# A change to a kernel

A Trainium2 kernel in raw Bass. Each change is traced through the code before it is run; then its result is given, and at the end why.

## The inputs

From the reference program:

~~~python
D_MODEL = 1024
BATCH = 1
SEQ = 256
DEPTH = 2
N_HEADS = 16
N_KV_HEADS = 4
HEAD_DIM = D_MODEL // N_HEADS
KV_GROUP = N_HEADS // N_KV_HEADS
QKV_DIM = (N_HEADS + 2 * N_KV_HEADS) * HEAD_DIM
SCALE = HEAD_DIM ** -0.5
GRID_W = 64
ROPE_THETA = 10000.0
ROPE_AXIS_DIM = HEAD_DIM // 2
Q_BLOCK = 128
WINDOW = 128
N_MIXERS = 2
N_REL_BUCKETS = 32
REL_MAX_DIST = 128
N_GROUPS = 4
EXPERTS_PER_GROUP = 4
N_EXPERTS = N_GROUPS * EXPERTS_PER_GROUP
TOP_K_IN_GROUP = 2
D_EXPERT = D_MODEL // 2
NORM_EPS = 1e-6
NEG_INF = -1e30
kernel_name = 'hybrid_axial_window_gqa_hier_moe_encoder'
_drawn_inputs = setup_inputs
def setup_inputs(seed: int = 0) -> dict:
    key = jax.random.key(seed)
    ks = jax.random.split(key, 16)
    f32 = jnp.float32
    nrm = lambda k, shape, scale: jax.random.normal(k, shape, f32) * scale
    return {
        'x': nrm(ks[0], (BATCH, SEQ, D_MODEL), 1.0),
        'ln_mix': 1.0 + nrm(ks[1], (DEPTH, D_MODEL), 0.02),
        'w_qkv': nrm(ks[2], (DEPTH, D_MODEL, QKV_DIM), D_MODEL ** -0.5),
        'q_norm': 1.0 + nrm(ks[3], (DEPTH, HEAD_DIM), 0.02),
        'k_norm': 1.0 + nrm(ks[4], (DEPTH, HEAD_DIM), 0.02),
        'w_o': nrm(ks[5], (DEPTH, N_HEADS * HEAD_DIM, D_MODEL), (N_HEADS * HEAD_DIM) ** -0.5),
        'rel_bias': nrm(ks[6], (N_HEADS, N_REL_BUCKETS), 0.5),
        'sinks': nrm(ks[7], (DEPTH // N_MIXERS, N_HEADS), 0.5),
        'ln_ffn': 1.0 + nrm(ks[8], (DEPTH, D_MODEL), 0.02),
        'w_group': nrm(ks[9], (DEPTH, D_MODEL, N_GROUPS), D_MODEL ** -0.5),
        'w_expert': nrm(ks[10], (DEPTH, D_MODEL, N_EXPERTS), D_MODEL ** -0.5),
        'w1': nrm(ks[11], (DEPTH, N_EXPERTS, D_MODEL, D_EXPERT), D_MODEL ** -0.5),
        'w3': nrm(ks[12], (DEPTH, N_EXPERTS, D_MODEL, D_EXPERT), D_MODEL ** -0.5),
        'w2': nrm(ks[13], (DEPTH, N_EXPERTS, D_EXPERT, D_MODEL), D_EXPERT ** -0.5),
    }
def setup_inputs(seed=0):
    import zlib
    import numpy as np
    out = dict(_drawn_inputs(seed))
    spreads = {}
    factors = {'ln_mix': 8.0, 'q_norm': 3.485, 'k_norm': 8.0, 'sinks': 8.0}
    for name, (base, spread) in spreads.items():
        noise = np.random.default_rng([zlib.crc32(name.encode()), seed]).standard_normal(out[name].shape)
        drawn = base * np.exp(spread * noise) if base else spread * noise
        out[name] = __import__('jax').numpy.asarray(drawn.astype(out[name].dtype))
    for name, factor in factors.items():
        out[name] = (out[name] * factor).astype(out[name].dtype)
    return out
~~~

## The kernel

This version passes the check below. Parts that the changes do not touch are left out, as marked.

~~~python
from contextlib import ExitStack
import concourse.bass as bass
import numpy as np
from concourse import mybir
F32 = mybir.dt.float32
I32 = mybir.dt.int32
ALU = mybir.AluOpType
ACT = mybir.ActivationFunctionType
AX = mybir.AxisListType.X
P = 128
D = 1024
SEQ = 256
TT = SEQ // P
KB = D // P
DEPTH = 2
HEADS, KV_HEADS, HD = 16, 4, 64
NQ, NKV = HEADS * HD, KV_HEADS * HD
SCALE = HD ** -0.5
EPS = 1e-6
NEG = -1e30
WINDOW = 128
BUCKETS = 32
GROUPS, PER_GROUP = 4, 4
# ... lines 24 to 27 left out
SLOTS = 32
ROUNDS = P // SLOTS
QUARTERS = 4
UNIT = 4096
LOGITS = GROUPS + EXPERTS
REL = 2 * SEQ
STEPS = 2 * TT
SLICES = 2 * STEPS
DUOS = 2 * SLICES
def shape_constants():
    i = np.arange(P)
    ident = np.eye(P, dtype=np.float32)
    before = (i[:, None] < i[None, :]).astype(np.float32)
    slot = np.broadcast_to(np.arange(SLOTS, dtype=np.float32), (P, SLOTS))
    place_no = slot + np.float32(1.0)
    group = np.broadcast_to(np.arange(EXPERTS, dtype=np.float32) // PER_GROUP, (P, EXPERTS))
    half = HD // 4
# ... lines 45 to 52 left out
    nb = BUCKETS // 2
# ... lines 54 to 61 left out
def encoder(nc, x, ln_mix, w_qkv, q_norm, k_norm, w_o, rel_bias, sinks, ln_ffn, w_group, w_expert,
            w1, w3, w2, table, spread, out):
    with ExitStack() as ctx:
        def sb(name, shape, dt=F32):
            return ctx.enter_context(nc.sbuf_tensor(name, shape, dt))
        def sem(name):
            return ctx.enter_context(nc.semaphore(name))
        x_sb = sb("x_sb", [P, TT, D])
        ring = sb("ring", [P, 6, UNIT])
        attw = sb("attw", [P, 5, UNIT])
        work = sb("work", [P, UNIT])
        TABLE = table.shape[1]
        consts = sb("consts", [P, TABLE])
        ones = sb("ones", [P, P])
        ropet = sb("ropet", [P, 2, 2, TT, HD])
        wr = sb("wr", [P, KB, LOGITS])
# ... lines 78 to 84 stand in the diff
        ps = ctx.enter_context(nc.psum_tensor("ps", [P, 8, 512], F32))
        bias_dram = nc.dram_tensor("bias_rows", (HEADS, REL), F32, kind="Internal").ap()
        o = 0
        ident, o = consts[:, o:o + P], o + P
        flip, o = consts[:, o:o + P], o + P
        before, o = consts[:, o:o + P], o + P
# ... lines 91 to 103 left out
        wo = attw[:, 3:5, :].rearrange("p u f -> p (u f)").rearrange("p (b f) -> p b f", b=KB)
        def odd_w13(which, kh):
            return w13_view(attw[:, 2 * which + kh, :])
        def odd_w2(kh):
            return ring_w2(1) if kh else w2_view(attw[:, 4, :])
        vv = attw[:, 0, 0:512].rearrange("p (t c) -> p t c", t=TT)
# ... lines 110 to 124 stand in the diff
        rel_rows = work[0:HEADS, 128:128 + BUCKETS]
        rel_t = posm[0:BUCKETS + 1, 0, :]
        xg = work[:, 0:2048].rearrange("p (k c) -> p k c", k=KB)
# ... lines 128 to 130 left out
        ropet_flat = ropet.rearrange("p w c t d -> p (w c t d)")
        pg = ropet_flat[:, 0:256].rearrange("p (t e s) -> p t e s", t=TT, e=PER_GROUP)
        pc = ropet_flat[:, 256:384].rearrange("p (t e s) -> p t e s", t=TT, e=2)
# ... lines 134 to 143 stand in the diff
        wkv_landed = [sem(f"wkv_landed{kh}") for kh in range(2)]
        wq_landed = [sem(f"wq_landed{a}") for a in range(2)]
        wo_landed = sem("wo_landed")
        even_landed = [sem(f"even_landed{u}") for u in range(5)]
        odd_landed = [sem(f"odd_landed{u}") for u in range(5)]
        last_landed = sem("last_landed")
        bias_written, out_written = sem("bias_written"), sem("out_written")
# ... lines 151 to 159 stand in the diff
        wo_done, attn_added = sem("wo_done"), sem("attn_added")
        logits_done, exp_in, exp_out, sel_ready = sem("logits_done"), sem("exp_in"), sem("exp_out"), sem("sel_ready")
# ... lines 162 to 185 left out
        extra = [MoeSems(f"x{L}_", 1) for L in range(DEPTH)]
        extra_landed = [sem(f"extra_landed{L}") for L in range(DEPTH)]
        SMALL = 16 * 5
        first_banks = (6, 7, 5, 4)
# ... lines 190 to 195 stand in the diff
        block = ctx.enter_context(nc.Block())
        @block.sync
        def _(sp):
            def load_wqkv(L, u):
                c = (NQ, 0, 512)[u]
                src = w_qkv[L].rearrange("(k p) f -> p k f", p=P)[:, :, c:c + 512]
                if u == 0:
                    for kh in range(2):
                        sp.dma_start(wqkv[u][:, 4 * kh:4 * kh + 4, :], src[:, 4 * kh:4 * kh + 4, :]).then_inc(wkv_landed[kh], 16)
                else:
                    sp.dma_start(wqkv[u], src).then_inc(wq_landed[u - 1], 16)
            def load_wo(L, a):
                wov = w_o[L].rearrange("(a c j d) f -> c d a j f", a=2, c=2, j=4)
                for c in range(2):
                    sp.dma_start(wo[HD * c:HD * c + HD, 4 * a:4 * a + 4, :], wov[c, :, a]).then_inc(wo_landed, 16)
            def load_unit(L, pair, u, landed, dst=None):
                view = (w1v, w3v, w2v)[u // 2]
                if dst is None:
                    dst = ring_w2(u % 2) if u >= 4 else ring_w13(u // 2, u % 2)
                for e in range(2):
                    sp.dma_start(dst[:, e], view[L, pair, u % 2, e]).then_inc(landed, 16)
# ... lines 217 to 240 left out
            sp.dma_start(x_sb[:, 0, :], xv[:, 0, :]).then_inc(x_landed[0], 16)
            sp.dma_start(gain_rows[0:DEPTH * KB, :], ln_mix.rearrange("l (k p) -> (l k) p", p=P)).then_inc(turn_landed, 16)
            sp.dma_start(rel_rows, rel_bias).then_inc(turn_landed, 16)
            sp.dma_start(x_sb[:, 1, :], xv[:, 1, :]).then_inc(x_landed[1], 16)
            load_wqkv(0, 0)
            load_wqkv(0, 1)
            sp.wait_ge(bias_copied, 1)
            sp.dma_start(bias_dram, bias_rows).then_inc(bias_written, 16)
# ... lines 249 to 252 left out
            load_unit(0, 0, 5, last_landed)
            for L in range(DEPTH):
# ... lines 255 to 260 stand in the diff
                load_odd(L, 1, (3, 4))
                for i in range(PAIRS - 1):
                    load_over(L, i)
                if L + 1 < DEPTH:
                    sp.wait_ge(main.w13_used, 4 * n - 3)
                    load_wqkv(L + 1, 0)
                    sp.wait_ge(main.w13_used, 4 * n - 2)
                    load_wqkv(L + 1, 1)
                    sp.wait_ge(main.w13_used, 4 * n - 1)
                    load_wqkv(L + 1, 2)
                    sp.wait_ge(main.w13_used, 4 * n)
                    sp.wait_ge(main.w2_used, 3 * n - 2)
                    for a in range(2):
                        load_wo(L + 1, a)
                with sp.If(more_rounds(sp, L) > 0):
                    with sp.Fori(0, ROUNDS - 1) as r:
                        with sp.Fori(0, PAIRS) as i:
                            sp.wait_ge(extra[L].w2_used, r * (3 * PAIRS) + 3 * i + 1)
                            for u in range(6):
                                load_unit(L, i, u, extra_landed[L])
                    sp.wait_ge(extra[L].scattered, (ROUNDS - 1) * PAIRS)
                if L + 1 < DEPTH:
# ... lines 283 to 290 stand in the diff
                else:
                    sp.wait_ge(moe_out_act, 2 * DEPTH)
                sp.dma_start(out.rearrange("b (t p) d -> p (b t) d", p=P)[:, tt, :],
                             x_sb[:, tt, :]).then_inc(out_written, 16)
            sp.wait_ge(out_written, 16 * TT)
        @block.gpsimd
        def _(pool):
# ... lines 298 to 300 left out
            for L in range(DEPTH):
                for w, g in enumerate((q_norm, k_norm)):
                    pool.dma_start(gqk[:, L, w, :], g[L:L + 1, :].broadcast_to([P, HD])).then_inc(small_landed, 16)
            pool.dma_start(sink[:, :], sinks.broadcast_to([P, HEADS])).then_inc(small_landed, 16)
            load_router(0)
# ... lines 306 to 318 stand in the diff
                tile = bass.AP(tensor=bias_dram.tensor, offset=start, ap=[[1, P], [REL, 2], [1, SEQ]])
                pool.dma_start(bias_sb[b], tile).then_inc(bias_landed[b], 16)
        @block.scalar
        def _(act):
            act.dma_start(consts[:, :], table).then_inc(table_landed, 16)
            act.dma_start(gain_rows[DEPTH * KB:2 * DEPTH * KB, :],
                          ln_ffn.rearrange("l (k p) -> (l k) p", p=P)).then_inc(turn_landed, 16)
            act.dma_start(spread_sb, spread).then_inc(spread_landed, 16)
            def square_x(n):
                for tt in range(TT):
                    if n == 0:
                        act.wait_ge(x_landed[tt], 16)
                    elif n % 2:
                        act.wait_ge(attn_added, 4 * (n // 2) + 2 * tt + 2)
# ... lines 333 to 335 left out
                    if tt:
                        act.wait_ge(squared, TT * n + tt)
# ... lines 338 to 397 stand in the diff
                act.wait_ge(rstd_ready, 2 * L + 2)
                for tt in range(TT):
                    act.wait_ge(seeded, TT * L + tt + 1)
                    act.activation(x_sb[:, tt, :], x_sb[:, tt, :], ACT.Copy, scale=rstd[:, tt:tt + 1]).then_inc(x_scaled, 1)
                for n in range(2):
                    act.wait_ge(exp_in, 2 * L + n + 1)
                    if n == 0:
                        act.activation(rt[8][:, 0:TT * GROUPS], rt[8][:, 0:TT * GROUPS], ACT.Exp).then_inc(exp_out, 1)
                    else:
                        act.activation(rt[9][:, 0:TT], rt[9][:, 0:TT], ACT.Exp).then_inc(exp_out, 1)
# ... lines 408 to 432 left out
        def _(dve):
            steps = [0]
            def step(ins):
                steps[0] += 1
                ins.then_inc(dve_step, 1)
                dve.wait_ge(dve_step, steps[0])
            dve.memset(ones[:, :], 1.0)
            dve.memset(rel_t[BUCKETS:BUCKETS + 1, :], NEG).then_inc(consts_set, 1)
            dve.wait_ge(gains_turned, 1)
            dve.tensor_copy(gains.rearrange("p n k -> p (n k)"), ps[:, 0, 0:2 * DEPTH * KB]).then_inc(gains_ready, 1)
            dve.tensor_copy(rel_t[0:BUCKETS, :], ps[0:BUCKETS, 0, 64:64 + HEADS]).then_inc(gains_ready, 1)
            dve.wait_ge(gains_ready, 2)
            def make_rotary_tables():
                dve.wait_ge(small_landed, SMALL)
                dve.wait_ge(table_landed, 16)
                for w in range(2):
                    g = gqk[:, 0, w, :].rearrange("p (a f s) -> p a f s", a=2, f=2)
                    for tt in range(TT):
                        for f in range(2):
                            dve.tensor_tensor(ropet[:, w, 0, tt, :].rearrange("p (a f s) -> p a f s", a=2, f=2)[:, :, f, :],
                                              g[:, :, f, :], rope_raw[:, 0, tt], ALU.mult)
                            ins = dve.scalar_tensor_tensor(
# ... lines 455 to 467 stand in the diff
                    for kh in range(2):
                        dve.wait_ge(xt_done, 4 * n + 2 * tt + kh + 1)
                        g = gains[:, n // 2 + DEPTH * (n % 2), 4 * kh:4 * kh + 4].unsqueeze(2).broadcast_to([P, 4, P])
                        dve.tensor_tensor(xT[:, 4 * kh:4 * kh + 4, P * tt:P * tt + P],
                                          ps[:, 4 + 2 * tt + kh, :].rearrange("p (k q) -> p k q", k=4), g,
                                          ALU.mult).then_inc(xt_copied, 1)
            def head_norm(L, g):
# ... lines 475 to 530 stand in the diff
                for h in range(2):
                    ins = dve.tensor_tensor_reduce(prob[:, b, h, :], bank[:, h, :], bias_sb[b][:, h, :], SCALE,
                                                   sink[:, h0 + h:h0 + h + 1], ALU.add, ALU.max, mx[:, u % 2, h:h + 1])
                step(ins)
                step(dve.tensor_tensor(sd[:, u % 2, :], sink[:, h0:h0 + 2], mx[:, u % 2, :], ALU.subtract))
                dve.tensor_scalar(nb[:, u % 2, :], mx[:, u % 2, :], -1.0, None, ALU.mult).then_inc(max_ready, 1)
            def duo_scale(L, u):
                dve.wait_ge(exp_done, DUOS * L + u + 1)
                total = sm[:, u % 2, :]
                if L == 1:
                    step(dve.tensor_tensor(rs[:, u % 2, :], total, se[:, u % 2, :], ALU.add))
                    total = rs[:, u % 2, :]
                step(dve.reciprocal(rc[:, u % 2, :], total))
                for h in range(2):
                    ins = dve.tensor_scalar(prob[:, u % 4, h, :], prob[:, u % 4, h, :], rc[:, u % 2, h:h + 1], None, ALU.mult)
# ... lines 546 to 555 stand in the diff
                                              by_tile(5, 8))
            oh1, sel, eg, e12 = by_tile(6, E), by_tile(7, E), by_tile(8, GROUPS), rt[9][:, 0:TT]
# ... lines 558 to 560 left out
            def choose(L):
# ... lines 562 to 566 left out
                for vals, top, at in ((lg8, top_g, at_g), (lm, top_e, at_e)):
                    for tt in range(TT):
                        ins = dve.max(top[:, tt, :], vals[:, tt, :])
                    step(ins)
                    for tt in range(TT):
                        ins = dve.max_index(at[:, tt, :], top[:, tt, :], vals[:, tt, :])
                    step(ins)
                    if vals is lg8:
                        for tt in range(TT):
                            ins = dve.tensor_scalar(off[:, tt, :], group_no, at[:, tt, 0:1], NEG, ALU.not_equal, ALU.mult)
                        step(ins)
                        step(dve.tensor_tensor(lm, le, off, ALU.add))
                for tt in range(TT):
                    ins = dve.tensor_scalar(oh1[:, tt, :], slot_no[:, 0:E], at_e[:, tt, 0:1], None, ALU.is_equal)
                step(ins)
                for tt in range(TT):
                    ins = dve.scalar_tensor_tensor(sel[:, tt, :], slot_no[:, 0:E], at_e[:, tt, 1:2], oh1[:, tt, :],
# ... lines 584 to 627 left out
            def moe_pair(L, m, R, i, group, j, first=False, last=False):
# ... lines 629 to 645 left out
                for tt in range(TT):
                    for e in range(2):
                        to, of = SLOTS * (2 * tt + e), SLOTS * (2 * e + tt)
                        ins = dve.tensor_copy(y_sb[to:to + SLOTS, 0:512], ps[of:of + SLOTS, 4, :])
# ... lines 650 to 661 left out
            for L in range(DEPTH):
                copy_xt(2 * L, 0)
                mean_square(2 * L)
                copy_xt(2 * L, 1)
                inverse_rms(2 * L)
# ... lines 667 to 687 stand in the diff
                copy_xt(2 * L + 1, 1)
                inverse_rms(2 * L + 1)
# ... lines 690 to 695 left out
                with dve.If(more_rounds(dve, L) > 0):
                    m = extra[L]
                    dve.wait_ge(main.scattered, PAIRS * (L + 1))
                    with dve.Fori(0, ROUNDS - 1) as r:
                        dve.tensor_scalar(posm[:, :, :], posm[:, :, :], -float(SLOTS), None, ALU.add).then_inc(m.pg_built, 1)
# ... lines 701 to 709 left out
        def _(pe):
            def turn_x(n, only=None):
                for tt in range(TT) if only is None else [only]:
                    if n == 0:
                        pe.wait_ge(x_landed[tt], 16)
                    elif n % 2:
                        pe.wait_ge(attn_added, 4 * (n // 2) + 2 * tt + 2)
                    elif tt == 0:
                        pe.wait_ge(moe_out_dve, n)
                    else:
                        pe.wait_ge(moe_out_act, n)
                    for kh in range(2):
                        for k in range(4):
                            c = (4 * kh + k) * P
                            last = pe.transpose(ps[:, 4 + 2 * tt + kh, P * k:P * k + P], x_sb[:, tt, c:c + P], ident)
                        last.then_inc(xt_done, 1)
# ... lines 726 to 729 left out
            pe.transpose(ps[0:BUCKETS, 0, 64:64 + HEADS], rel_rows, ident[0:HEADS, 0:HEADS]).then_inc(gains_turned, 1)
            branched = []
            for L in range(DEPTH):
                order = ident if L == 0 else flip
                turn_x(2 * L)
                if L == 0:
                    pe.wait_ge(gains_ready, 2)
# ... lines 737 to 785 stand in the diff
                                             qT[HD * c:HD * c + HD, a, tt, 2 * jj + h, :],
                                             kT[HD * c:HD * c + HD, a, :], start=True, stop=True,
                                             tile_position=(HD * c, 0))
                            if h:
# ... lines 790 to 844 stand in the diff
                        last = pe.matmul(ps[:, 2 * tt + half, :], ident, x_sb[:, tt, 512 * half:512 * half + 512], start=True, stop=True)
# ... lines 846 to 848 left out
                for tt in range(TT):
                    pe.wait_ge(xt_copied, 8 * L + 6 + 2 * tt)
# ... lines 851 to 857 left out
                E = EXPERTS
# ... lines 859 to 861 left out
                def gather(m, q, bank):
                    room = ps[:, bank, :].rearrange("p (k e t s) -> p k e t s", k=2, e=PER_GROUP, t=TT)
# ... lines 864 to 992 left out
~~~

## The check

Each version is built for the chip and then run in the instruction-level simulator with its race detector on. The run must end, and the outputs must be finite and agree with the reference within bounds. A version can fail by a data race, a semaphore race, a deadlock, NaN or inf, wrong values, a read of memory that it has not written, or a refusal by the build. The simulator fills memory that was never written with NaN and refuses most reads of bytes that still belong to an earlier tile.

## Change 1, to the kernel above

~~~diff
--- before.py
+++ after.py
@@ -78,7 +78,7 @@
         gqk = sb("gqk", [P, DEPTH, 2, HD])
         gains = sb("gains", [P, 2 * DEPTH, KB])
         sink = sb("sink", [P, HEADS])
-        stat = sb("stat", [P, 71])
+        stat = sb("stat", [P, 95])
         posm = sb("posm", [P, TT, EXPERTS])
         comb = sb("comb", [P, TT, EXPERTS])
         flag = sb("flag", [P, DEPTH], I32)
@@ -110,15 +110,14 @@
         kT = attw[:, 0, 512:1024].rearrange("p (a t) -> p a t", a=2)
         qn = attw[:, 0, 1024:2048].rearrange("p (b c) -> p b c", b=2)
         kn = attw[:, 0, 2048:2560].rearrange("p (t c) -> p t c", t=TT)
-        pT = [attw[:, 0, o:o + 1024].rearrange("p (c t q) -> p c t q", c=2, t=TT) for o in (2048, 1024)]
+        pT = [attw[:, 0, o:o + 1024].rearrange("p (c t q) -> p c t q", c=2, t=TT) for o in (2048, 3072)]
         qT = attw[:, 1, 0:2048].rearrange("p (a t j q) -> p a t j q", a=2, t=TT, j=4)
         prob = attw[:, 1, 2048:4096].rearrange("p (b h k) -> p b h k", b=4, h=2)
         xT = work[:, 0:2048].rearrange("p (k t) -> p k t", k=KB)
         oT = work[:, 0:2048].rearrange("p (b t) -> p b t", b=KB)
         t0, t1, t2, sq = (work[:, 2048 + 512 * n:2560 + 512 * n] for n in range(4))
         square_dump = work[:, 2048:3072]
-        bias_sb = [room.rearrange("p (h k) -> p h k", h=2) for room in
-                   (attw[:, 0, 3072:3584], attw[:, 0, 3584:4096], ropet.rearrange("p w c t d -> p (w c t d)"), t2)]
+        bias_sb = [ring[:, 5, 512 * b:512 * b + 512].rearrange("p (h k) -> p h k", h=2) for b in range(4)]
         bias_rows = work[0:HEADS, 3072:3584]
         spread_sb = work[0:BUCKETS + 1, 3584:4096]
         gain_rows = work[0:2 * DEPTH * KB, 0:128]
@@ -134,10 +133,11 @@
         pcT = ropet_flat[:, 384:512]
         rt = [work[:, 2048 + 64 * n:2112 + 64 * n] for n in range(14)]
         top_at = work[:, 3840:3840 + 8 * 2 * TT].bitcast(mybir.dt.uint32)
-        ssq, ms, root, rstd = stat[:, 0:2], stat[:, 2:4], stat[:, 4:6], stat[:, 6:8]
+        ssq, ms, rstd = stat[:, 0:2], stat[:, 2:4], stat[:, 6:8]
         ms_r2 = stat[:, 8:10]
-        hs, hm, hr, hrq = (stat[:, 10 + 8 * n:18 + 8 * n] for n in range(4))
-        mx, nb, sm, sd, se, rc, rs = (stat[:, 42 + 4 * n:46 + 4 * n].rearrange("p (b h) -> p b h", b=2) for n in range(7))
+        hs, hm, hr = (stat[:, 10 + 8 * n:18 + 8 * n] for n in range(3))
+        q_scale = stat[:, 63:95].rearrange("p (t h) -> p t h", t=TT)
+        mx, nb, sm, sd, se, rc, rs = (stat[:, 34 + 4 * n:38 + 4 * n].rearrange("p (b h) -> p b h", b=2) for n in range(7))
         x_landed = [sem(f"x_landed{tt}") for tt in range(TT)]
         table_landed, small_landed = sem("table_landed"), sem("small_landed")
         turn_landed, spread_landed, wr_landed = sem("turn_landed"), sem("spread_landed"), sem("wr_landed")
@@ -151,9 +151,10 @@
         bias_landed = [sem(f"bias_landed{b}") for b in range(4)]
         consts_set, gains_turned, gains_ready = sem("consts_set"), sem("gains_turned"), sem("gains_ready")
         bias_made, bias_copied, rope_ready = sem("bias_made"), sem("bias_copied"), sem("rope_ready")
-        squared, ms_ready, root_ready, rstd_ready = sem("squared"), sem("ms_ready"), sem("root_ready"), sem("rstd_ready")
+        squared, ms_ready, ms_log, rstd_ready = sem("squared"), sem("ms_ready"), sem("ms_log"), sem("rstd_ready")
         xt_done, xt_copied = sem("xt_done"), sem("xt_copied")
-        qkv_done, sq_done, hms_ready, hroot_ready = sem("qkv_done"), sem("sq_done"), sem("hms_ready"), sem("hroot_ready")
+        qkv_done, sq_done, hms_ready, hms_log, hroot_ready = (sem("qkv_done"), sem("sq_done"), sem("hms_ready"), sem("hms_log"),
+                                                              sem("hroot_ready"))
         qkn_ready, turned, turn_copied = sem("qkn_ready"), sem("turned"), sem("turn_copied")
         scored, max_ready, exp_done, p_ready = sem("scored"), sem("max_ready"), sem("exp_done"), sem("p_ready")
         pt_done, pt_copied, pv_done, o_copied = sem("pt_done"), sem("pt_copied"), sem("pv_done"), sem("o_copied")
@@ -190,6 +191,10 @@
         w1v = w1.rearrange("l (q e) (h k p) f -> l q h e p k f", e=2, h=2, p=P)
         w3v = w3.rearrange("l (q e) (h k p) f -> l q h e p k f", e=2, h=2, p=P)
         w2v = w2.rearrange("l (q e) (h k p) f -> l q h e p k f", e=2, h=2, p=P)
+        def duo_place(u):
+            step, b = divmod(u, 4)
+            a, tt = divmod(step, 2)
+            return tt, 8 * a + 4 * (b % 2) + 2 * (b // 2)
         def more_rounds(eng, L):
             eng.wait_ge(flag_ready, L + 1)
             return eng.value_load(flag[0:1, L:L + 1], min_val=0, max_val=1)
@@ -255,6 +260,9 @@
                 n = PAIRS * (L + 1)
                 sp.wait_ge(qkv_done, 6 * (L + 1))
                 load_odd(L, 1, (2,))
+                if L:
+                    sp.wait_ge(max_ready, DUOS * (L + 1))
+                    load_unit(L, 0, 5, last_landed)
                 sp.wait_ge(pv_done, SLICES * (L + 1))
                 load_odd(L, 1, (0, 1))
                 sp.wait_ge(wo_done, 4 * (L + 1))
@@ -283,8 +291,6 @@
                     load_even(L + 1, 0, range(3))
                     sp.wait_ge(bias_landed[3], 16)
                     load_even(L + 1, 0, range(3, 5))
-                    sp.wait_ge(bias_landed[3], 16 * STEPS)
-                    load_unit(L + 1, 0, 5, last_landed)
             for tt in range(TT):
                 if tt == 0:
                     sp.wait_ge(moe_out_dve, 2 * DEPTH)
@@ -306,13 +312,10 @@
             pool.wait_ge(logits_done, 1)
             load_router(1)
             pool.wait_ge(bias_written, 16)
-            pool.wait_ge(qkv_done, 6 * (DEPTH - 1) + 2)
-            pool.wait_ge(qkn_ready, 6 * (DEPTH - 1))
+            pool.wait_ge(qkv_done, 6 * (DEPTH - 1) + 1)
             for u in range(DUOS):
-                s, b = divmod(u, 4)
-                tt, a = divmod(s, 2)
-                c, jj = b % 2, b // 2
-                h = 8 * a + 4 * c + 2 * jj
+                b = u % 4
+                tt, h = duo_place(u)
                 if u >= 4:
                     pool.wait_ge(max_ready, DUOS + u - 3)
                 start = h * REL + P - P * tt
@@ -338,60 +341,81 @@
                     act.activation(square_dump, x_sb[:, tt, :], ACT.Square,
                                    accum_out=ssq[:, tt:tt + 1]).then_inc(squared, 1)
                 act.wait_ge(ms_ready, n + 1)
-                act.activation(root, ms, ACT.Sqrt).then_inc(root_ready, 1)
+                act.activation(ms, ms, ACT.Ln).then_inc(ms_log, 1)
+                act.wait_ge(ms_log, n + 1)
+                act.activation(rstd, ms, ACT.Exp, scale=-0.5).then_inc(rstd_ready, 1)
             for L in range(DEPTH):
+                act.preload_act_table_set("natural_log_exp_and_others")
                 square_x(2 * L)
                 if L == 0:
                     act.wait_ge(bias_made, 1)
                     act.copy(bias_rows, ps[0:HEADS, 3, 0:REL]).then_inc(bias_copied, 1)
-                for g in range(6):
-                    nh = KV_HEADS if g < 2 else 8
+                def square_heads(g):
+                    w = KV_HEADS * HD if g < 2 else 512
                     act.wait_ge(qkv_done, 6 * L + g + 1)
-                    if g == 0:
-                        act.wait_ge(rstd_ready, 2 * L + 1)
-                    if L == 0 and g == 0:
-                        act.wait_ge(bias_written, 16)
                     if 6 * L + g:
                         act.wait_ge(hms_ready, 6 * L + g)
-                    act.activation(sq[:, 0:nh * HD], ps[:, g, 0:nh * HD], ACT.Square).then_inc(sq_done, 1)
+                    act.activation(sq[:, 0:w], ps[:, g, 0:w], ACT.Square).then_inc(sq_done, 1)
+                def inverse_head_rms(g):
+                    nh = KV_HEADS if g < 2 else 8
                     act.wait_ge(hms_ready, 6 * L + g + 1)
-                    act.activation(hr[:, 0:nh], hm[:, 0:nh], ACT.Sqrt).then_inc(hroot_ready, 1)
-                    if g == 3:
-                        act.wait_ge(turned, 5 * L + 1)
-                        act.copy(kT.rearrange("p a t -> p (a t)"), ps[:, 6, :]).then_inc(turn_copied, 1)
-                    if g == 4:
-                        act.wait_ge(turned, 5 * L + 2)
-                        act.copy(qT[:, 0, 0].rearrange("p j q -> p (j q)"), ps[:, 7, :]).then_inc(turn_copied, 1)
-                act.wait_ge(consts_set, 1)
-                act.activation(stat[:, 70:71], ones[:, 0:1], ACT.Exp)
+                    act.activation(hm[:, 0:nh], hm[:, 0:nh], ACT.Ln).then_inc(hms_log, 1)
+                    act.wait_ge(hms_log, 6 * L + g + 1)
+                    act.activation(hr[:, 0:nh], hm[:, 0:nh], ACT.Exp, scale=-0.5).then_inc(hroot_ready, 1)
+                def copy_k():
+                    act.wait_ge(turned, 5 * L + 1)
+                    act.copy(kT.rearrange("p a t -> p (a t)"), ps[:, 6, :]).then_inc(turn_copied, 1)
                 def copy_q(n):
                     a, tt = divmod(n, 2)
                     act.wait_ge(turned, 5 * L + 2 + n)
-                    act.copy(qT[:, a, tt].rearrange("p j q -> p (j q)"), ps[:, 7 - n % 2, :]).then_inc(turn_copied, 1)
-                copy_q(1)
-                copy_q(2)
+                    act.copy(qT[:, a, tt].rearrange("p j q -> p (j q)"),
+                             ps[:, (7, 6, 4, 5)[n], :]).then_inc(turn_copied, 1)
+                def exps(u):
+                    act.wait_ge(max_ready, DUOS * L + u + 1)
+                    if u >= 4:
+                        act.wait_ge(pt_done, DUOS * L + u - 3)
+                    tt, h0 = duo_place(u)
+                    for h in range(2):
+                        src, scale = ((ps[:, u % 4, 256 * h:256 * h + 256], q_scale[:, tt, h0 + h:h0 + h + 1]) if L == 0 else
+                                      (prob[:, u % 4, h, :], 1.0))
+                        last = act.activation(prob[:, u % 4, h, :], src, ACT.Exp, bias=nb[:, u % 2, h:h + 1],
+                                              scale=scale, accum_out=sm[:, u % 2, h:h + 1])
+                    if L == 1:
+                        last = act.activation(se[:, u % 2, :], sd[:, u % 2, :], ACT.Exp)
+                    last.then_inc(exp_done, 1)
                 def copy_probs(u):
                     v, c = divmod(u, 2)
                     act.wait_ge(pt_done, DUOS * L + u + 1)
                     if v >= 2:
                         act.wait_ge(pv_done, SLICES * L + v - 1)
                     act.copy(pT[v % 2][:, c],
-                             ps[:, 4 + u % 2, :].rearrange("p (t q) -> p t q", t=TT)).then_inc(pt_copied, 1)
-                for u in range(DUOS):
-                    act.wait_ge(max_ready, DUOS * L + u + 1)
-                    if u >= 4:
-                        act.wait_ge(pt_done, DUOS * L + u - 3)
-                    for h in range(2):
-                        src, scale = (ps[:, u % 4, 256 * h:256 * h + 256], SCALE) if L == 0 else (prob[:, u % 4, h, :], 1.0)
-                        last = act.activation(prob[:, u % 4, h, :], src, ACT.Exp, bias=nb[:, u % 2, h:h + 1],
-                                              scale=scale, accum_out=sm[:, u % 2, h:h + 1])
-                    if L == 1:
-                        last = act.activation(se[:, u % 2, :], sd[:, u % 2, :], ACT.Exp)
-                    last.then_inc(exp_done, 1)
-                    if u == 0:
+                             ps[:, 6, :].rearrange("p (t q) -> p t q", t=TT)).then_inc(pt_copied, 1)
+                for g in range(4):
+                    if L == 0 and g == 0:
+                        act.wait_ge(bias_written, 16)
+                    square_heads(g)
+                    if g == 3:
+                        copy_k()
+                    inverse_head_rms(g)
+                copy_q(0)
+                exps(0)
+                copy_q(1)
+                exps(1)
+                square_heads(4)
+                exps(2)
+                copy_probs(0)
+                inverse_head_rms(4)
+                for u in range(3, DUOS):
+                    exps(u)
+                    if u == 7:
+                        square_heads(5)
+                    copy_probs(u - 2)
+                    if u == 5:
+                        copy_q(2)
+                    if u == 7:
+                        inverse_head_rms(5)
+                    if u == 9:
                         copy_q(3)
-                    if u >= 2:
-                        copy_probs(u - 2)
                 copy_probs(DUOS - 2)
                 copy_probs(DUOS - 1)
                 square_x(2 * L + 1)
@@ -455,13 +479,11 @@
                                 ropet[:, w, 1, tt, :].rearrange("p (a f s) -> p a f s", a=2, f=2)[:, :, f, :],
                                 g[:, :, 1 - f, :], -1.0 if f == 0 else 1.0, rope_raw[:, 1, tt], ALU.mult, ALU.mult)
                 ins.then_inc(rope_ready, 1)
-                dve.wait_ge(rope_ready, 1)
+                step(dve.tensor_tensor(gqk[:, 1, 1, :], gqk[:, 1, 1, :], gqk[:, 1, 0, :], ALU.mult))
             def mean_square(n):
                 dve.wait_ge(squared, TT * (n + 1))
                 dve.tensor_scalar(ms, ssq, 1.0 / D, EPS, ALU.mult, ALU.add).then_inc(ms_ready, 1)
             def inverse_rms(n):
-                dve.wait_ge(root_ready, n + 1)
-                dve.reciprocal(rstd, root).then_inc(rstd_ready, 1)
                 dve.wait_ge(rstd_ready, n + 1)
             def copy_xt(n, only=None):
                 for tt in range(TT) if only is None else [only]:
@@ -475,56 +497,66 @@
                 tt, part = g % 2, g // 2
                 nh = KV_HEADS if part == 0 else 8
                 w = nh * HD
-                dve.wait_ge(sq_done, 6 * L + g + 1)
-                step(dve.tensor_reduce(hs[:, 0:nh], sq[:, 0:w].rearrange("p (h d) -> p h d", h=nh), AX, ALU.add))
-                dve.tensor_scalar(hm[:, 0:nh], hs[:, 0:nh], ms_r2[:, tt:tt + 1], EPS, ALU.mult, ALU.add).then_inc(hms_ready, 1)
-                dve.wait_ge(hroot_ready, 6 * L + g + 1)
-                step(dve.reciprocal(hrq[:, 0:nh], hr[:, 0:nh]))
-                step(dve.tensor_scalar(hs[:, 0:nh], hrq[:, 0:nh], rstd[:, tt:tt + 1], None, ALU.mult))
                 heads = lambda ap: ap[:, 0:w].rearrange("p (h d) -> p h d", h=nh)
-                step(dve.tensor_tensor(heads(t0), heads(ps[:, g, :]), hs[:, 0:nh].unsqueeze(2).broadcast_to([P, nh, HD]), ALU.mult))
-                if g == 5:
-                    duo_max(L, 0)
+                by_j = lambda ap: ap[:, 0:w].rearrange("p (c j d) -> p c j d", j=4, c=2)
+                shaped = by_j if part else heads
+                raw = ps[:, g, :]
                 if part == 0:
-                    dve.wait_ge(qkv_done, 6 * L + 2)
-                    dve.tensor_scalar(vv[:, tt, :], ps[:, g, 256:512], rstd[:, tt:tt + 1], None, ALU.mult)
                     dst = kn[:, tt, :].rearrange("p (h d) -> p h d", h=nh)
-                    shaped = lambda ap: ap[:, 0:w].rearrange("p (h d) -> p h d", h=nh)
                 else:
                     slot = 2 * (part - 1) + tt
-                    if slot >= 2:
-                        dve.wait_ge(turned, 5 * L + slot)
                     dst = qn[:, slot % 2, :].rearrange("p (j c d) -> p c j d", j=4, c=2)
-                    shaped = lambda ap: ap[:, 0:w].rearrange("p (c j d) -> p c j d", j=4, c=2)
-                which = 0 if part else 1
-                if L == 0:
+                def rotate(src):
+                    which = 0 if part else 1
                     C, S = ropet[:, which, 0, tt, :], ropet[:, which, 1, tt, :]
-                    step(dve.tensor_tensor(heads(t1), heads(t0), C.unsqueeze(1).broadcast_to([P, nh, HD]), ALU.mult))
+                    dve.tensor_tensor(heads(t1), heads(src), C.unsqueeze(1).broadcast_to([P, nh, HD]), ALU.mult)
                     split = lambda ap: ap[:, 0:w].rearrange("p (h a f s) -> p h a f s", h=nh, a=2, f=2)
                     Sf = S.rearrange("p (a f s) -> p a f s", a=2, f=2)
                     for f in range(2):
                         for a in range(2):
-                            ins = dve.tensor_tensor(split(t2)[:, :, a, f, :], split(t0)[:, :, a, 1 - f, :],
+                            ins = dve.tensor_tensor(split(t2)[:, :, a, f, :], split(src)[:, :, a, 1 - f, :],
                                                     Sf[:, a, f, :].unsqueeze(1).broadcast_to([P, nh, HD // 4]), ALU.mult)
                     step(ins)
+                    if part and slot >= 2:
+                        dve.wait_ge(turned, 5 * L + slot)
                     dve.tensor_tensor(dst, shaped(t1), shaped(t2), ALU.add).then_inc(qkn_ready, 1)
+                dve.wait_ge(sq_done, 6 * L + g + 1)
+                step(dve.tensor_reduce(hs[:, 0:nh], sq[:, 0:w].rearrange("p (h d) -> p h d", h=nh), AX, ALU.add))
+                dve.tensor_scalar(hm[:, 0:nh], hs[:, 0:nh], ms_r2[:, tt:tt + 1], EPS, ALU.mult, ALU.add).then_inc(hms_ready, 1)
+                if part and L == 0:
+                    rotate(raw)
+                dve.wait_ge(hroot_ready, 6 * L + g + 1)
+                if part and L == 0:
+                    step(dve.tensor_scalar(q_scale[:, tt, 8 * part - 8:8 * part], hr, rstd[:, tt:tt + 1], SCALE, ALU.mult, ALU.mult))
+                    return
+                step(dve.tensor_scalar(hs[:, 0:nh], hr[:, 0:nh], rstd[:, tt:tt + 1], None, ALU.mult))
+                if part:
+                    if slot >= 2:
+                        dve.wait_ge(turned, 5 * L + slot)
+                    for c in range(2):
+                        ins = dve.tensor_tensor(dst[:, c], by_j(raw)[:, c],
+                                                hs[:, 4 * c:4 * c + 4].unsqueeze(2).broadcast_to([P, 4, HD]), ALU.mult)
+                    ins.then_inc(qkn_ready, 1)
+                    return
+                step(dve.tensor_tensor(heads(t0), heads(raw), hs[:, 0:nh].unsqueeze(2).broadcast_to([P, nh, HD]), ALU.mult))
+                dve.wait_ge(qkv_done, 6 * L + 2)
+                dve.tensor_scalar(vv[:, tt, :], ps[:, g, 256:512], rstd[:, tt:tt + 1], None, ALU.mult)
+                if L == 0:
+                    rotate(t0)
                 else:
-                    gain = gqk[:, L, which, :]
-                    if part:
-                        for c in range(2):
-                            ins = dve.tensor_tensor(dst[:, c], shaped(t0)[:, c], gain.unsqueeze(1).broadcast_to([P, 4, HD]), ALU.mult)
-                    else:
-                        ins = dve.tensor_tensor(dst, shaped(t0), gain.unsqueeze(1).broadcast_to([P, nh, HD]), ALU.mult)
-                    ins.then_inc(qkn_ready, 1)
+                    dve.tensor_tensor(dst, heads(t0), gqk[:, L, 1, :].unsqueeze(1).broadcast_to([P, nh, HD]),
+                                      ALU.mult).then_inc(qkn_ready, 1)
             def duo_max(L, u):
                 bank = ps[:, u % 4, :].rearrange("p (h k) -> p h k", h=2)
                 dve.wait_ge(scored, DUOS * L + u + 1)
                 if L == 0:
                     step(dve.tensor_reduce(mx[:, u % 2, :], bank, AX, ALU.max))
-                    dve.tensor_scalar(nb[:, u % 2, :], mx[:, u % 2, :], -SCALE, None, ALU.mult).then_inc(max_ready, 1)
+                    tt, h0 = duo_place(u)
+                    dve.scalar_tensor_tensor(nb[:, u % 2, :], mx[:, u % 2, :], -1.0, q_scale[:, tt, h0:h0 + 2],
+                                             ALU.mult, ALU.mult).then_inc(max_ready, 1)
                     return
                 s, b = divmod(u, 4)
-                h0 = 8 * (s % 2) + 4 * (b % 2) + 2 * (b // 2)
+                tt, h0 = duo_place(u)
                 dve.wait_ge(bias_landed[b], 16 * (s + 1))
                 if u >= 4:
                     dve.wait_ge(pt_done, DUOS * L + u - 3)
@@ -546,10 +578,12 @@
                 ins.then_inc(p_ready, 1)
                 dve.wait_ge(p_ready, DUOS * L + u + 1)
             def copy_o(L, s):
-                tt, a = divmod(s, 2)
+                a, tt = divmod(s, 2)
                 dve.wait_ge(pv_done, SLICES * L + 2 * s + 2)
+                if s == 0:
+                    dve.wait_ge(qkv_done, 6 * (L + 1))
                 dve.tensor_copy(oT[:, 4 * a:4 * a + 4, P * tt:P * tt + P],
-                                ps[:, 6 + s % 2, :].rearrange("p (j q) -> p j q", j=4)).then_inc(o_copied, 1)
+                                ps[:, 7, :].rearrange("p (j q) -> p j q", j=4)).then_inc(o_copied, 1)
             E = EXPERTS
             by_tile = lambda n, w: rt[n][:, 0:TT * w].rearrange("p (t w) -> p t w", t=TT)
             lg8, top_g, le, off, lm, top_e = (by_tile(0, 8), by_tile(1, 8), by_tile(2, E), by_tile(3, E), by_tile(4, E),
@@ -667,21 +701,26 @@
                 step(dve.scalar_tensor_tensor(ms_r2, rstd, 1.0 / HD, rstd, ALU.mult, ALU.mult))
                 if L == 0:
                     make_rotary_tables()
-                for g in range(6):
+                for g in range(4):
                     head_norm(L, g)
+                duo_max(L, 0)
                 for u in range(1, DUOS):
                     duo_max(L, u)
                     duo_scale(L, u - 1)
-                    if u >= 8 and u % 4 == 0:
-                        copy_o(L, u // 4 - 2)
+                    if u == 2:
+                        head_norm(L, 4)
+                    if u == 6:
+                        head_norm(L, 5)
+                    if u % 4 == 3 and u >= 7:
+                        copy_o(L, u // 4 - 1)
                 duo_scale(L, DUOS - 1)
-                copy_o(L, STEPS - 2)
-                copy_o(L, STEPS - 1)
                 for n in range(4):
                     tt, half = divmod(n, 2)
                     dve.wait_ge(wo_done, 4 * L + n + 1)
                     xs = x_sb[:, tt, 512 * half:512 * half + 512]
-                    dve.tensor_tensor(xs, xs, ps[:, n, :], ALU.add).then_inc(attn_added, 1)
+                    dve.tensor_tensor(xs, xs, ps[:, (4, 5, 2, 3)[n], :], ALU.add).then_inc(attn_added, 1)
+                    if n == 1:
+                        copy_o(L, STEPS - 1)
                     if n == 3:
                         copy_xt(2 * L + 1, 0)
                 mean_square(2 * L + 1)
@@ -737,49 +776,45 @@
                     pe.wait_ge(consts_set, 1)
                     pe.wait_ge(spread_landed, 16)
                     pe.matmul(ps[0:HEADS, 3, 0:REL], rel_t, spread_sb, start=True, stop=True).then_inc(bias_made, 1)
-                for g in range(6):
+                def qkv(g, ks=range(KB)):
                     part, tt = divmod(g, 2)
-                    pe.wait_ge(xt_copied, 8 * L + 2 * tt + 2)
-                    if g in (4, 5):
-                        pe.wait_ge(xt_copied, 8 * L + 4)
-                    if L == 0 and g == 3:
-                        pe.wait_ge(bias_copied, 1)
-                    if part:
-                        pe.wait_ge(wq_landed[part - 1], 16 * (L + 1))
-                    for k in range(KB):
+                    if ks[0] == 0:
+                        pe.wait_ge(xt_copied, 8 * L + 2 * tt + 2)
+                        if L == 0 and g == 3:
+                            pe.wait_ge(bias_copied, 1)
+                        if part:
+                            pe.wait_ge(wq_landed[part - 1], 16 * (L + 1))
+                    for k in ks:
                         if part == 0 and k % 4 == 0:
                             pe.wait_ge(wkv_landed[k // 4], 16 * (L + 1))
                         last = pe.matmul(ps[:, g, :], xT[:, k, P * tt:P * tt + P], wqkv[part][:, k, :],
                                          start=(k == 0), stop=(k == KB - 1))
-                    last.then_inc(qkv_done, 1)
-                    if g == 3:
-                        pe.wait_ge(xt_copied, 8 * L + 4)
-                        pe.wait_ge(qkn_ready, 6 * L + 2)
-                        for a in range(2):
-                            for t in range(TT):
-                                last = pe.transpose(ps[:, 6, 256 * a + P * t:256 * a + P * t + P],
-                                                    kn[:, t, P * a:P * a + P], ident)
-                        last.then_inc(turned, 1)
-                    if g == 4:
-                        pe.wait_ge(qkn_ready, 6 * L + 3)
-                        for j in range(4):
-                            last = pe.transpose(ps[:, 7, P * j:P * j + P], qn[:, 0, P * j:P * j + P], order)
-                        last.then_inc(turned, 1)
+                    if ks[-1] == KB - 1:
+                        last.then_inc(qkv_done, 1)
+                def turn_k():
+                    pe.wait_ge(qkn_ready, 6 * L + 2)
+                    pe.wait_ge(xt_copied, 8 * L + 4)
+                    for a in range(2):
+                        for t in range(TT):
+                            last = pe.transpose(ps[:, 6, 256 * a + P * t:256 * a + P * t + P],
+                                                kn[:, t, P * a:P * a + P], ident)
+                    last.then_inc(turned, 1)
                 def turn_q(n):
                     pe.wait_ge(qkn_ready, 6 * L + 3 + n)
-                    pe.wait_ge(turn_copied, 5 * L + n)
+                    if n == 1:
+                        pe.wait_ge(turn_copied, 5 * L + 1)
                     for j in range(4):
-                        last = pe.transpose(ps[:, 7 - n % 2, P * j:P * j + P], qn[:, n % 2, P * j:P * j + P], order)
+                        last = pe.transpose(ps[:, (7, 6, 4, 5)[n], P * j:P * j + P], qn[:, n % 2, P * j:P * j + P], order)
                     last.then_inc(turned, 1)
                 def scores(v):
-                    tt, a, jj = v // 4, v // 2 % 2, v % 2
+                    step, jj = divmod(v, 2)
+                    a, tt = divmod(step, 2)
                     if v < 2:
-                        pe.wait_ge(turn_copied, 5 * L + 2)
                         pe.wait_ge(qkn_ready, 6 * L + 2 + 2 * v)
                     else:
                         pe.wait_ge(exp_done if L == 0 else max_ready, DUOS * L + 2 * v - 2)
-                    if v == 2:
-                        pe.wait_ge(turn_copied, 5 * L + 5)
+                    if jj == 0:
+                        pe.wait_ge(turn_copied, 5 * L + 2 + step)
                     for h in range(2):
                         for c in range(2):
                             last = pe.matmul(ps[:, 2 * jj + c, 256 * h:256 * h + 256],
@@ -790,55 +825,93 @@
                                 last.then_inc(scored, 1)
                 def turn_probs(u):
                     pe.wait_ge(p_ready, DUOS * L + u + 1)
-                    if u >= 2:
-                        pe.wait_ge(pt_copied, DUOS * L + u - 1)
+                    if u:
+                        pe.wait_ge(pt_copied, DUOS * L + u)
+                    else:
+                        pe.wait_ge(turn_copied, 5 * L + 3)
                     for t in range(TT):
                         for h in range(2):
                             q0 = 256 * t + P * h
-                            last = pe.transpose(ps[:, 4 + u % 2, q0:q0 + P], prob[:, u % 4, h, P * t:P * t + P], order)
+                            last = pe.transpose(ps[:, 6, q0:q0 + P], prob[:, u % 4, h, P * t:P * t + P], order)
                     last.then_inc(pt_done, 1)
                 def weigh(v):
                     s, jj = divmod(v, 2)
-                    a = s % 2
+                    a = s // 2
                     pe.wait_ge(pt_copied, DUOS * L + 2 * v + 2)
-                    if s >= 2:
-                        pe.wait_ge(o_copied, STEPS * L + s - 1)
+                    if s and not jj:
+                        pe.wait_ge(o_copied, STEPS * L + s)
                     for t in range(TT):
                         for c in range(2):
                             kv = HD * (2 * a + c)
-                            last = pe.matmul(ps[HD * c:HD * c + HD, 6 + s % 2, 256 * jj:256 * jj + 256],
+                            last = pe.matmul(ps[HD * c:HD * c + HD, 7, 256 * jj:256 * jj + 256],
                                              vv[:, t, kv:kv + HD], pT[v % 2][:, c, t, :],
                                              start=(t == 0), stop=(t == TT - 1), tile_position=(0, HD * c))
                     last.then_inc(pv_done, 1)
-                def project(n):
+                def project(n, bs):
                     tt, half = divmod(n, 2)
-                    for b in range(KB):
-                        last = pe.matmul(ps[:, n, :], oT[:, b, P * tt:P * tt + P], wo[:, b, 512 * half:512 * half + 512],
+                    if bs[0] == 0:
+                        pe.wait_ge(wo_landed, 64 * (L + 1))
+                        pe.wait_ge(o_copied, STEPS * L + tt + 1)
+                        if tt == 0:
+                            pe.wait_ge(turn_copied, 5 * L + 5)
+                        else:
+                            pe.wait_ge(exp_done if L == 0 else max_ready, DUOS * (L + 1))
+                    if bs[0] <= 4 <= bs[-1]:
+                        pe.wait_ge(o_copied, STEPS * L + tt + 3)
+                    for b in bs:
+                        last = pe.matmul(ps[:, (4, 5, 2, 3)[n], :], oT[:, b, P * tt:P * tt + P], wo[:, b, 512 * half:512 * half + 512],
                                          start=(b == 0), stop=(b == KB - 1))
-                    last.then_inc(wo_done, 1)
+                    if bs[-1] == KB - 1:
+                        last.then_inc(wo_done, 1)
+                for g in range(3):
+                    qkv(g)
+                turn_k()
+                qkv(3)
+                turn_q(0)
+                qkv(4, range(0, 2))
+                scores(0)
+                qkv(4, range(2, 4))
                 turn_q(1)
-                scores(0)
-                turn_q(2)
+                qkv(4, range(4, 6))
                 scores(1)
-                turn_q(3)
+                qkv(4, range(6, 8))
                 for v in range(SLICES):
                     turn_probs(2 * v)
+                    if v == 0:
+                        qkv(5, range(0, 2))
+                    if v == 1:
+                        qkv(5, range(2, 4))
+                    if v == 2:
+                        qkv(5, range(6, 8))
+                    if v == 4:
+                        project(0, range(0, 2))
+                    if v == 5:
+                        project(0, range(2, 4))
+                    if v == 6:
+                        project(1, range(0, 2))
+                    if v == 7:
+                        project(0, range(4, 6))
                     turn_probs(2 * v + 1)
+                    if v:
+                        weigh(v - 1)
+                    if v == 1:
+                        turn_q(2)
+                    if v == 3:
+                        turn_q(3)
                     if v + 2 < SLICES:
                         scores(v + 2)
-                    if v:
-                        weigh(v - 1)
-                pe.wait_ge(wo_landed, 64 * (L + 1))
-                pe.wait_ge(exp_done if L == 0 else max_ready, DUOS * (L + 1))
-                pe.wait_ge(o_copied, STEPS * L + 2)
-                project(0)
+                    if v == 1:
+                        qkv(5, range(4, 6))
+                    if v == 6:
+                        project(1, range(2, 4))
+                    if v == 7:
+                        project(0, range(6, 8))
+                project(1, range(4, 8))
                 weigh(SLICES - 1)
-                project(1)
-                pe.wait_ge(o_copied, STEPS * (L + 1))
-                for n in range(2, 4):
-                    project(n)
-                    if n == 2:
-                        turn_x(2 * L + 1, 0)
+                project(2, range(0, 4))
+                project(2, range(4, 8))
+                turn_x(2 * L + 1, 0)
+                project(3, range(0, 8))
                 turn_x(2 * L + 1, 1)
                 def seed(tt):
                     for half in range(2):
~~~

### Trace

1. Hunks in order.
 - `stat` widens from 71 to 95 columns (96 bytes more per partition). `root` and `hrq` go, `q_scale` is new, and `mx..rs` move.
 - `pT[1]` moves to `attw[:, 0, 3072:4096]`. `bias_sb` moves to `ring[:, 5, 0:2048]`.
 - Semaphores `ms_log` and `hms_log` are added, and `root_ready` goes.
 - `duo_place` is added, with `a` as the slow index of a step.
 - SP: the layer-1 load of unit 5 moves behind `max_ready`.
 - Pool: the waits before the bias tiles shrink, and the order comes from `duo_place`.
 - ACT: inverse roots are made with Ln and Exp. Squares, copies and exps are interleaved anew.
 - DVE: `rope_ready` wait gone, gains product added, `head_norm` rewritten, groups 4 and 5 moved into the duo loop, `copy_o` reads bank 7, the attention add reads banks 4, 5, 2, 3.
 - PE: `qkv` and `project` are split, turns use banks 7, 6, 4, 5, probabilities use bank 6, outputs bank 7.

2. `stat` layout. `hs`, `hm`, `hr` take 10:34. Seven 4-wide fields from 34 end at 62. `q_scale` takes 63:95, which is 32 = 2 x 16 columns. Nothing overlaps, and the removed `stat[:, 70:71]` write no longer falls inside `q_scale`.

3. Does `pT[1]` meet a live buffer? It held two bias tiles before, and those now sit in `ring`. `qn` at 1024:2048 stays clear, which matters because `turn_q(2)` and `turn_q(3)` now come late. `pT[0]` covers `kn` (2048:2560); `copy_probs(0)` waits for `pt_done`, which PE gives after `turn_k`. Clear.

4. Bias tiles in `ring` unit 5. The Pool waits for `qkv_done` >= 7. PE reaches that after all of its layer-0 matmuls, and matmuls complete in program order by the Trainium skill's TensorE page. The reload waits `max_ready` >= 32, after the last `tensor_tensor_reduce` reading the tiles. The views behind `ring_w2` are left out, so its exact unit is not shown; the number suggests unit 5.

5. Inverse roots. `ms` is overwritten by Ln after `ms_ready`, and `ms_log` guards the Exp. DVE waits `rstd_ready` n+1 before it writes `ms` again. For heads, `hms_log` reaches 6L+g+1 before Exp reads `hm`. The DVE wait on `hroot_ready` precedes the next `hm` write. Exp(-0.5 ln m) is m to the power -1/2, so `hr * rstd * SCALE` is the wanted row factor of a raw q.

6. Rotary tables: `rope_ready` is no longer waited for. The gains product is wrapped in `step`, which is issued behind the table writes on DVE's FIFO, and its completion is waited for. The product puts the q gain onto k for layer 1, which leaves the dot product unchanged.

7. Semaphore constants are DUOS = 16, SLICES = 8, STEPS = 4. `scores(0)` needs `turn_copied` 2 (`copy_k`, `copy_q(0)`). `scores(2)` needs 3, `scores(4)` 4, `scores(6)` 5. The banks freed in turn: `turn_q(1)` on bank 6 waits `turn_copied` 5L+1, and `turn_probs(0)` on bank 6 waits 5L+3. `project(0)` on bank 4 waits 5L+5. All match the ACT copies that read those banks.

8. Can the new interleaving of ACT, DVE and PE stall? Layer 0, first trips. DVE runs `head_norm` 0 to 3, `duo_max(0)`, then u=1: `duo_max(1)`, `duo_scale(0)`. Then u=2: `duo_max(2)` (max_ready 3), `duo_scale(1)`, `head_norm(4)`, waiting `sq_done` 5. ACT has `exps(0)`, `copy_q(1)`, `exps(1)`, `square_heads(4)`, giving `sq_done` 5 with only `max_ready` 2 behind it. PE finishes `qkv(4)` after `scores(1)`, which needs `qkn_ready` 4. `exps(2)` needs `max_ready` 3, `copy_probs(0)` needs `pt_done` 1, then `inverse_head_rms(4)` lets DVE go on. Group 4 is sound.

9. Middle trips, ACT. u=3: `exps(3)` needs `max_ready` 4; u=4 needs 5 and `scores(2)`. u=5 needs 6, then `copy_probs(3)`, `copy_q(2)` with `turned` 4, given by `turn_q(2)` at PE's v=1. u=6: `exps(6)` needs `max_ready` 7, given by `duo_max(6)` after `scores(3)`. `copy_probs(4)` needs `pt_done` 5. All of these are reachable.

10. Then group 5. DVE at u=6 issues `duo_max(6)`, leaving `max_ready` at 7, then `duo_scale(5)`, then by `if u == 6: head_norm(L, 5)` it waits `dve.wait_ge(sq_done, 6 * L + g + 1)`, that is 6. The sixth `sq_done` can come only from `square_heads(5)`. ACT reaches it by
 `for u in range(3, DUOS): exps(u)` / `if u == 7: square_heads(5)`,
 so `exps(7)` comes first. It waits `act.wait_ge(max_ready, DUOS * L + u + 1)`, that is 8.

11. Who brings `max_ready` to 8? Only `duo_max` increments it, once per call. The eighth is `duo_max(0, 7)`, issued on DVE in trip u=7, after `head_norm(0, 5)`. DVE waits for ACT's `sq_done` 6, while ACT waits for DVE's `max_ready` 8. Both queues are strict FIFO, so neither instruction can overtake.

12. Might another producer break the cycle? `sq_done` is incremented in `square_heads` alone, with five calls made before `exps(7)` (groups 0 to 3 and 4). The hidden ranges around `duo_max` and `duo_scale` do not stand between these calls. PE adds `qkv_done` 6 at v=2, but on ACT that satisfies only the wait inside `square_heads(5)`, never reached. The cycle holds in layer 0 on every schedule.

13. Remaining places. `copy_o(2)` at DVE u=15 serves `project(0, range(4, 6))`, whose wait is o_copied 3; `weigh(5)` is issued at v=6, so that part would be fine. `project(2, range(4, 8))` waits o_copied 4, given by `copy_o(3)` after n=1. `weigh(2)` waits `o_copied` 1, from u=7. No race is seen before the stall.

14. Weighing: accesses before trip 6 are ordered as steps 3 to 9 show, and no operand printed looks illegal. The certain fault is the circular wait of steps 10 and 11, met in layer 0 with DVE at `sq_done` >= 6 and ACT at `max_ready` >= 8. The forecast is a deadlock.

Verdict before the run: it deadlocks (chance of passing: 3 in 100).

### Result

The version deadlocked.

~~~text
DeadlockException: Deadlock detected!
simulate(): machine quiescent with 12 timeline(s) still parked — deadlock:
  Core 0: DVE waits for ACT, ACT waits for DVE.
  The program has branches, so an instruction said to be still to come may never run.
  Core 0: DVE is stuck at I-1284 (TensorReduce, kernel.py:524): sq_done (Sem142) is 5 and must be >= 6. ACT I-635 (Activation, kernel.py:358) would add 1, but comes 4 instructions after I-630, where ACT is stuck; 6 more instructions would add to it.
  Core 0: ACT is stuck at I-630 (EventSemaphore, just before kernel.py:381): max_ready (Sem150) is 7 and must be >= 8. DVE I-1301 (TensorScalarPtr, kernel.py:555) would add 1, but comes 12 instructions after I-1284, where DVE is stuck; 24 more instructions would add to it.
  Core 0: PL is stuck at I-502 (DMACopy, kernel.py:305): logits_done (Sem159) is 0 and must be >= 1. PE I-2979 (Matmult, kernel.py:9
~~~

## Trying a fix

Steps 10 and 11 found it: DVE stands in `head_norm(0, 5)` with `sq_done` at 5, ACT before `exps(7)` with `max_ready` at 7. Moving `head_norm(L, 5)` to trip 7 puts `duo_max(7)` first, matching ACT's `u == 7` placement. The Pool line is cut off and only waits downstream.

~~~diff
--- before.py
+++ after.py
@@ -710,5 +710,5 @@
                     if u == 2:
                         head_norm(L, 4)
-                    if u == 6:
+                    if u == 7:
                         head_norm(L, 5)
                     if u % 4 == 3 and u >= 7:
~~~

`duo_max(7)` now brings `max_ready` to 8 before DVE asks for `sq_done` 6, so ACT passes `exps(7)` and squares group 5. `qkv_done` 6 comes at PE's v=2, and `turn_q(3)` at v=3 asks only for `qkn_ready` 6. `q_scale` for group 5 is first read by duo 12. Traced to `copy_o(3)`, the waits close in both layers. A hidden alias, or a race the stall concealed, remains the risk. Chance of passing: 84 in 100.

The patched version failed with a data race.

~~~text
RaceCondition: Single-core race (core 0)
WRITE(stat) without proper synchronization with prior op READ(stat) which is DVE instruction #304, but this WRITE is only synchronized with DVE instructions through #303.
Prior Instruction I-1861 : DVE TensorTensor wait:S[dve_step]>=82 out=[dt.float32@attw_set+1024:[[20480, 128], [128, 4], [1, 64]]] in=[dt.float32@ps_set+1024:[[4096, 128], [1, 256]], dt.float32@stat_set+10:[[95, 128], [1, 4], [0, 64]]] op=AluOpType.mult 
Current Instruction I-1864 : DVE TensorReduce wait:S[sq_done]>=10 out=[dt.float32@stat_set+10:[[95, 128], [1, 8]]] in=[dt.float32@work_set+3584:[[4096, 128], [64, 8], [1, 64]]] op=AluOpType.add axis=AxisListType.X  update:S[dve_step]++1
~~~

### A second try, on top of the first

The first fault is gone: the deadlock cleared, and a race it had hidden shows. `sq_done` >= 10 is 6 * 1 + 3 + 1, so I-1864 is the `tensor_reduce` of `head_norm(1, 3)`, writing `hs` at `stat` column 10. I-1861 is the last multiply of `head_norm(1, 2)`, which reads columns of `hs` straight into `dst`. It only increments `qkn_ready`; DVE waits for no completion of it, so knowledge ends at #303. The change set this off by dropping the `step` on `t0`, which used to read `hs`. A repair can wait for that multiply before `hs` is rewritten. Waiting for `qkn_ready` at 6L+g+1 supplies it, since groups run in order. The k branch still reads `hs` under `step`, and layer 0 reads no `hs` for q after `hm`.

~~~diff
--- before.py
+++ after.py
@@ -538,4 +538,5 @@
                                                 hs[:, 4 * c:4 * c + 4].unsqueeze(2).broadcast_to([P, 4, HD]), ALU.mult)
                     ins.then_inc(qkn_ready, 1)
+                    dve.wait_ge(qkn_ready, 6 * L + g + 1)
                     return
                 step(dve.tensor_tensor(heads(t0), heads(raw), hs[:, 0:nh].unsqueeze(2).broadcast_to([P, nh, HD]), ALU.mult))
~~~

The wait counts DVE's own increments: groups 0 to 2 of layer 1 bring `qkn_ready` to 9, exactly the value asked after group 2, so it cannot stall. The next reduce is then ordered after both multiplies. Groups 3 to 5 are covered alike. Layer 0 does not reach this branch. Layer 1's late groups, the bias tiles in `ring` and the reload of unit 5 have yet to run; their waits trace clean, so only an unseen alias weighs against it. Chance of passing: 80 in 100.

The patched version passed the check.

The run confirms both edits together, though the patched version was not run on a chip. They cure both faults. The wait is needed only after group 2; after groups 3 to 5 a later `step` already covers the reads. The second try calls I-1861 "the last multiply", which "only increments `qkn_ready`". Its input at `stat_set+10` makes it the first, `c = 0`, with no increment. The wait on the second covers it in order.

## Why change 1 failed

A queue's later instruction cannot supply a semaphore while an earlier wait blocks it. The order comes from the code, and the Trainium skill's PSUM page calls the ScalarE and VectorE queues strict FIFO. A chip would therefore hang too (not run). Before the change, ACT squared all six groups before its first exp, and DVE ran all six `head_norm` calls before the duo loop, so no group's square stood behind a later duo's maximum.

The second fault has its own rule. The race detector wants the completion of an earlier read by a DVE instruction observed before DVE overwrites those bytes; queue order alone does not satisfy it. Completion of a later compute instruction on DVE covers the earlier compute ones, which is why one wait serves both multiplies. This run does not show whether a chip would return wrong data there.

The trace in hindsight. The forecast was right. Steps 10 and 11 decided it. Step 12 ruled out another producer, and the result settles that for the sixth `sq_done`. Step 8's claim that group 4 gets through agrees with `sq_done` standing at 5. Step 4 rested on left-out lines for the unit behind `ring_w2`. That doubt and the waits of step 13 lay past the stall, and the pass of the patched version shows no fault from either in the simulator. Steps 13 and 14 looked for races only before the stall; the reuse of `hs` between groups 2 and 3 of layer 1 lay beyond it and was not examined.

To carry over. When work is interleaved into loops on two in-order engines, write both issue orders side by side at each insertion point. Check that the increment each wait needs is not issued behind a wait on the other engine that itself needs an increment still to come after this wait. When a waited-for step is removed, also check what scratch its completion kept safe to overwrite.
